# A change to a kernel

A Trainium2 kernel in raw Bass. Each change is traced through the code before it is run; then its result is given, and at the end why.

## The inputs

From the reference program:

~~~python
D_MODEL = 1024
BATCH = 1
SEQ = 1024
DEPTH = 1
DEC_BATCH = 8
DEC_SEQ = 8
PAST_LEN = 2048
PAGE_SIZE = 128
H_ATT = 8
DH_ATT = 64
H_IDX = 8
D_IDX = 64
TOPK_MAX = 256
Q_BLOCK = 128
LRU_W = 512
LRU_BLOCKS = 8
LRU_BS = LRU_W // LRU_BLOCKS
CONV_W = 4
LRU_C = 8.0
H_MEM = 4
DH_MEM = 128
N_MEM = 256
D_FF = 2816
N_BRANCH = 3
EPS = 1e-6
IN_SIZES = (H_ATT * DH_ATT, H_ATT * DH_ATT, H_ATT * DH_ATT, H_IDX * D_IDX, D_IDX, H_IDX,
            LRU_W, LRU_W, H_MEM * DH_MEM, N_BRANCH * D_MODEL)
D_IN = sum(IN_SIZES)
kernel_name = "hybrid_dsa_rglru_memxattn_macaron_step"
~~~

The reference program's inputs, by name, type and shape:

~~~text
x_prompt: float32 [1, 1024, 1024]
x_sample: float32 [8, 8, 1024]
cache_k: float32 [1, 160, 128, 8, 64]
cache_v: float32 [1, 160, 128, 8, 64]
cache_kidx: float32 [1, 160, 128, 64]
page_table: int32 [8, 16]
cache_mem_k: float32 [1, 8, 256, 4, 128]
cache_mem_v: float32 [1, 8, 256, 4, 128]
state_conv: float32 [1, 8, 3, 512]
state_h: float32 [1, 8, 512]
mem_prompt: float32 [1, 256, 1024]
norm_ffn1_g: float32 [1, 1024]
w_ffn1_in: float32 [1, 1024, 5632]
w_ffn1_out: float32 [1, 2816, 1024]
norm_mix_g: float32 [1, 1024]
w_in: float32 [1, 1024, 6728]
q_norm_g: float32 [1, 64]
k_norm_g: float32 [1, 64]
w_attn_o: float32 [1, 512, 1024]
conv_w: float32 [1, 4, 512]
conv_b: float32 [1, 512]
lru_wa: float32 [1, 8, 64, 64]
lru_ba: float32 [1, 512]
lru_wi: float32 [1, 8, 64, 64]
lru_bi: float32 [1, 512]
lru_lambda: float32 [1, 512]
w_lru_o: float32 [1, 512, 1024]
norm_mem_g: float32 [1, 1024]
w_mem_kv: float32 [1, 1024, 1024]
mem_q_norm_g: float32 [1, 128]
mem_k_norm_g: float32 [1, 128]
w_mem_o: float32 [1, 512, 1024]
w_out: float32 [1, 1024, 1024]
norm_ffn2_g: float32 [1, 1024]
w_ffn2_in: float32 [1, 1024, 5632]
w_ffn2_out: float32 [1, 2816, 1024]
~~~

## The kernel

This version passes the check below. Parts that the changes do not touch are left out, as marked.

~~~python
from contextlib import ExitStack, contextmanager
import numpy as np
import concourse.bass as bass
from concourse import mybir
F32 = mybir.dt.float32
F32R = mybir.dt.float32r
BF16 = mybir.dt.bfloat16
I32 = mybir.dt.int32
ALU = mybir.AluOpType
ACT = mybir.ActivationFunctionType
AX = mybir.AxisListType
P = 128
SEQ = 1024
DEC_B = 8
DEC_T = 8
NS = DEC_B * DEC_T
NT = SEQ + NS
D = 1024
KT = D // P
D_FF = 2816
H = 8
DH = 64
HD = H * DH
# ... lines 24 to 29 left out
N_MEM = 256
# ... lines 31 to 34 left out
TAKEN = -3e38
# ... lines 36 to 57 left out
    def sem(name):
        given.append(nc.alloc_semaphore(name=name))
        return given[-1]
# ... lines 61 to 65 left out
AT_C = AT_W + 9 * 4096
# ... lines 67 to 69 left out
AT_B = AT_END - 14592
def transposes_pe(pe, nc, jobs, ident, bank, ready, evicted, done):
    for n, job in enumerate(jobs):
        for sem, value in job["needs"]:
# ... lines 74 to 82 left out
def transposes_evict(eng, copy, jobs, which, bank, done, evicted):
    for n, job in enumerate(jobs):
        if n % 2 != which:
            continue
# ... lines 87 to 97 left out
class Operands:
# ... lines 99 to 104 left out
    def __init__(self, sem, mem, bank, bank_t, x, gain, ones, ident, tag, first_bank, small, hi_order=HI_ORDER, lo_order=LO_ORDER):
        self.bank, self.bank_t, self.x, self.gain, self.ones, self.ident = bank, bank_t, x, gain, ones, ident
# ... lines 107 to 114 left out
        self.root = mem.at(f"op_root{tag}", [P, 9], F32, small)
# ... lines 116 to 122 left out
    def act_table(self, act):
        act.wait_ge(self.eps_set, 1)
        act.activation(self.root[:, 8:9], self.eps[:, 0:1], ACT.Sqrt)
    def act_root(self, act, s, squares):
# ... lines 127 to 129 left out
        out = act.activation(self.root[:, first:full], squares[:, first:full], ACT.Sqrt, bias=self.eps[:, 0:1],
                             scale=1.0 / D)
        if last > full:
            out = act.activation(self.root[0:NS, full:last], squares[0:NS, full:last], ACT.Sqrt,
                                 bias=self.eps[0:NS, 0:1], scale=1.0 / D)
        out.then_inc(self.rooted, 1)
    def dve_invert(self, dve, s):
# ... lines 137 to 139 left out
        out = dve.reciprocal(self.root[:, first:full], self.root[:, first:full])
        if last > full:
            out = dve.reciprocal(self.root[0:NS, full:last], self.root[0:NS, full:last])
        out.then_inc(self.inverted, 1)
    def dve_diag(self, dve, s, tiles=None):
# ... lines 145 to 148 left out
        for t in tiles or range(first, last):
            w = TT[t][1]
            dve.tensor_scalar(self.diag[0:w, t - first, 0:w], self.ident[0:w, 0:w], self.root[0:w, t:t + 1], None,
# ... lines 152 to 235 left out
class Feed:
# ... lines 237 to 239 left out
    def __init__(self, sem, mem, bank, bank_t, ops, x, raw, w_hi, w_lo, w_in, w_out, tag, start=FIRST, turned=0):
        self.bank, self.bank_t, self.ops, self.x = bank, bank_t, ops, x
        self.start, self.turned = start, turned
# ... lines 243 to 313 left out
    def high_part(self, act, p):
# ... lines 315 to 330 left out
        act.copy(self.ring_hi[(p + self.turned) % self.RING], self.source(p)).then_inc(self.high, 1)
    def low_part(self, pool, p):
        pool.wait_ge(self.high, p + 1)
        pool.tensor_tensor(self.ring_lo[(p + self.turned) % self.RING], self.source(p), self.ring_hi[(p + self.turned) % self.RING].bitcast(F32),
                           ALU.subtract).then_inc(self.low, 1)
    def out_low_part(self, dve, i, n):
        p = PIECES * i + 2 * OPS + n
        dve.wait_ge(self.high, p + 1)
        dve.tensor_tensor(self.ring_lo[(p + self.turned) % self.RING], self.source(p), self.ring_hi[(p + self.turned) % self.RING].bitcast(F32),
                          ALU.subtract).then_inc(self.low_out, 1)
    def last_low_part(self, dve, i, t):
        p = PIECES * i + OPS * t + A22
        if i < self.ROUNDS:
            dve.wait_ge(self.high, p + 1)
            dve.tensor_tensor(self.ring_lo[(p + self.turned) % self.RING], self.source(p),
                              self.ring_hi[(p + self.turned) % self.RING].bitcast(F32),
# ... lines 347 to 376 left out
    def product(self, pe, g, n):
# ... lines 378 to 396 left out
        hi, lo = self.ring_hi[(p + self.turned) % self.RING], self.ring_lo[(p + self.turned) % self.RING]
# ... lines 398 to 400 left out
    def down(self, pe, i, hooks, after=None):
# ... lines 402 to 405 left out
        def part(j, c, r, start, stop):
            p = PIECES * i + 14 + 2 * (j // 4) + r
            hi, lo = self.ring_hi[(p + self.turned) % self.RING], self.ring_lo[(p + self.turned) % self.RING]
# ... lines 409 to 468 left out
    def on_act(self, act, hooks, first_highs):
        for i in range(self.ROUNDS):
# ... lines 471 to 500 left out
            if turn:
# ... lines 502 to 507 left out
                continue
# ... lines 509 to 537 left out
    def add(self, dve, i, j):
# ... lines 539 to 546 left out
        dve.scalar_tensor_tensor(to, self.bank_t[:, b:b + 2, 0:w], 0.5, to, ALU.mult, ALU.add).then_inc(self.x_added, 1)
# ... lines 548 to 666 left out
def decoder_step(nc, I, O):
    ctx = ExitStack()
    with ctx:
        mem = Memory(nc)
        bank_t = ctx.enter_context(nc.psum_tensor("bank", [P, 8, 512], F32))
        bank = [bank_t[:, b, :] for b in range(8)]
# ... lines 673 to 681 left out
        ident16 = mem.at("ident16", [P, P], BF16, AT_C + 1536)
# ... lines 683 to 689 left out
        bias = mem.at("bias", [P, 36 * P], BF16, AT_B)
# ... lines 691 to 697 left out
        with phase(nc) as sem:
            ops1 = Operands(sem, mem, bank, bank_t, x, column("g_ffn1", 0, KT), ones, ident, "_ffn1", 7, AT_C + 3808)
            feed1 = Feed(sem, mem, bank, bank_t, ops1, x, raw, w_hi, w_lo, I["w_ffn1_in"][0], I["w_ffn1_out"][0],
                         "_ffn1")
            (set_sp, set_between, set_pool, set_boxes, set_pe_hooks, set_act, set_act_hooks, set_dve,
             set_dve_hooks, set_first_highs) = setup_and_feed(nc, sem, mem, bank, feed1, x, ident, ones, ones_half, ident16, par, misc, I)
# ... lines 704 to 707 left out
            mix_sp, mix_pool, mix_pe, mix_act, mix_dve, mix_next, last_values = mixing_inputs(
                nc, sem, mem, bank, feed1, norm_mix, x, x_kept, h_hi, h_lo, raw, w_hi, w_lo, ident, I, O, scratch,
                bias, bias_s, rep, misc, column, m_hi, m_lo)
# ... lines 711 to 752 left out
        rq = mem.at("rq", [P, 8, 12], F32, AT_B - 512)
        with phase(nc) as sem:
            kh_sp, kh_pool, kh_pe, kh_act, kh_dve, kh_after = keys_and_heads(
                nc, sem, mem, bank, ident, ones, column, raw, w_hi, w_lo, qT, kT, qmT, mkT, mv, rq, I, O, scratch,
                mix_next, m_hi, m_lo, last_values)
            ops2 = Operands(sem, mem, bank, bank_t, x, column("g_ffn2", 0, KT), ones, ident, "_ffn2", 6, AT_C + 3904,
                            PLAIN_ORDER, PLAIN_ORDER)
            feed2 = Feed(sem, mem, bank, bank_t, ops2, x, raw, w_hi, w_lo, I["w_ffn2_in"][0], I["w_ffn2_out"][0],
# ... lines 761 to 763 left out
            att_sp, att_pool, att_pe, att_act, att_dve, att_prefetch, att_stack = attention(
                nc, sem, mem, bank, bank_t, ident, ident16, qT, kT, qmT, mkT, mv, rq, bias, bias_s, rep, I, O, mg_tail,
# ... lines 766 to 813 left out
def setup_and_feed(nc, sem, mem, bank, feed, x, ident, ones, ones_half, ident16, par, misc, I):
# ... lines 815 to 831 left out
    turned = sem("turned")
# ... lines 833 to 842 left out
    jobs = []
    for t, (t0, w) in enumerate(TT):
        for half in range(2):
            jobs.append(dict(
# ... lines 847 to 850 left out
    jobs[0]["needs"].append((made, 3))
    jobs.insert(8, dict(src=[prow[:, :]], dst=par[:, :], psum=lambda b: b[:, 0:N_ROWS],
# ... lines 853 to 856 left out
    def turn(pe, n):
        job = jobs[n]
# ... lines 859 to 867 left out
        mm.then_inc(turned, 1)
    def evict(eng, copy, n):
        job = jobs[n]
        eng.wait_ge(turned, n + 1)
        copy(job["dst"], job["psum"](slot(n))).then_inc(evicted if n < 9 else late_evicted, 1)
    def square(act, t):
# ... lines 874 to 878 left out
        act.activation(junk, xin[t][0:w, :].rearrange("p (k n) -> p k n", k=KT), ACT.Square,
                       accum_out=ssq[0:w, t:t + 1]).then_inc(squared, 1)
# ... lines 881 to 893 left out
    def on_pool(pool):
        pool.memset(ident[:, :], 0.0).then_inc(cleared, 1)
        pool.memset(ident16[:, :], 0.0).then_inc(cleared, 1)
        pool.memset(ones[:, :], 1.0).then_inc(made, 1)
        pool.wait_ge(cleared, 2)
        for m in (ident, ident16):
# ... lines 900 to 983 left out
    def constants(dve):
# ... lines 985 to 990 left out
        for e in range(2):
            dve.tensor_copy(misc["spread"][DH:DH + H, e * NS:(e + 1) * NS].rearrange("p (h t) -> p h t", h=H),
                            ident[DH:DH + H, DH:DH + H].unsqueeze(2).to_broadcast([H, H, DEC_T]))
# ... lines 994 to 1001 left out
def results(nc, sem, mem, bank, feed, x, ident, O):
    early = mem.at("rows_early", [P, D], F32, AT_A + 13312)
    rows = mem.at("rows", [P, 5, D], F32, AT_H)
    turned, evicted = sem("y_turned"), [sem("y_evicted_act"), sem("y_evicted_dve")]
# ... lines 1006 to 1014 left out
    def turn(pe, b, t, half):
# ... lines 1016 to 1018 left out
        mm.then_inc(turned, 1)
# ... lines 1020 to 1026 left out
    def late_evicted(eng, m):
        if by[m]:
            eng.wait_ge(evicted[1], sum(by[:m + 1]))
        else:
            eng.wait_ge(evicted[0], N0 + m + 1 - sum(by[:m + 1]))
    def late_turn(pe, m):
        for before in range(m - 1, -1, -1):
# ... lines 1034 to 1047 left out
    def act_hooks(act, i, t, n):
        if t == 0 and n == 2 and FROM <= i < FROM + N0:
# ... lines 1050 to 1052 left out
            act.wait_ge(turned, i - FROM + 1)
            act.copy(early[:, half * 512:(half + 1) * 512], bank[2][:, :]).then_inc(evicted[0], 1)
    def late_evict(eng, copy, m, me):
        t, half = LATE[m]
        w = TT[t][1]
        if by[m] == me:
            eng.wait_ge(turned, N0 + m + 1)
# ... lines 1060 to 1081 left out
class NormBehind:
# ... lines 1083 to 1146 left out
    def act_root(self, act, c):
# ... lines 1148 to 1150 left out
        act.activation(self.rs[:, t0:t0 + w], self.bank[c][:, 0:w], ACT.Sqrt, bias=self.eps[:, 0:1],
                       scale=1.0 / D).then_inc(self.rooted, 1)
# ... lines 1153 to 1203 left out
class Indexer:
    def __init__(self):
        self.order = [2, 3, 4, 5, 6, 7, "S"]
        window = {2: (15, 19), 3: (20, 27), 4: (29, 38), 5: (41, 53), 6: (55, 69), 7: (71, 87)}
        self.jobs = []
        self.slots = {}
        self.of_block = {}
        for i in self.order[:-1]:
            keys = (i + 1) * P
            mine = [(i, h, k0, min(512, keys - k0)) for h in range(H) for k0 in range(0, keys, 512)]
            a, b = window[i]
            self.of_block[i] = range(len(self.jobs), len(self.jobs) + len(mine))
            for n, job in enumerate(mine):
                self.slots.setdefault(a + n * (b - a) // len(mine), []).append(len(self.jobs))
                self.jobs.append(job)
# ... lines 1219 to 1224 left out
def bias_at(i):
    return i * (i + 1) // 2 * P
def mixing_inputs(nc, sem, mem, bank, feed, norm, x, x_kept, h_hi, h_lo, raw, w_hi, w_lo, ident, I, O, scratch, bias, bias_s, rep, misc, column, m_hi, m_lo):
# ... lines 1228 to 1255 left out
    qi_s = place("qi_s", [P, DEC_B, 2, H, DEC_T], F32, 2 * DEC_B * NS * 4)
    qi = place("qi", [P, 4, NT], F32, 4 * NT * 4)
    S = place("S", [P, 2, SEQ], F32, 2 * SEQ * 4)
# ... lines 1259 to 1261 left out
    kk_lo = place("kk_lo", [P, SEQ], F32R, SEQ * 4)
    qq = place("qq", [P, H, P], F32R, H * P * 4)
    kw_rows = place("kw_rows", [P, 9, DH + H], F32, 9 * (DH + H) * 4)
# ... lines 1265 to 1315 left out
    qq_by = qq[:, :, :].rearrange("p (j e) c -> p e j c", e=2)
# ... lines 1317 to 1499 left out
    def on_pe(pe):
# ... lines 1501 to 1510 left out
        def sample_dots(job):
            b = job % DEC_B
            pe.wait_ge(kx_copied, job + 1)
            if job == 0:
                pe.wait_ge(qi_placed, 2 * H)
# ... lines 1516 to 1541 left out
        def prompt_dots(m):
            i, h, k0, w = ix.jobs[m]
# ... lines 1544 to 1550 left out
            pe.matmul(out, qq[:, h, :], kk_hi[:, k0:k0 + w], start=True, stop=False)
            pe.matmul(out, qq[:, h, :], kk_lo[:, k0:k0 + w], start=False, stop=True).then_inc(dots, 1)
        def turn_v(n):
            j = units[n][1]
            pe.wait_ge(evicted, 3 * (n + 1))
            if j == 0:
                pe.wait_ge(relued, len(ix.jobs))
# ... lines 1558 to 1601 left out
        for q, (n, c) in enumerate(order):
# ... lines 1603 to 1620 left out
            if n == EARLY and c == 0:
# ... lines 1622 to 1627 left out
                pe.matmul(bank[7][:, 0:NS], misc["spread"][DH:DH + H, :],
                          kw[DH:DH + H, SEQ:NT], start=True, stop=True).then_inc(kw_turned, 1)
# ... lines 1630 to 1657 left out
    def on_act(act):
# ... lines 1659 to 1678 left out
        def evict(q):
# ... lines 1680 to 1703 left out
            elif kind == "v":
                if j == 0 and c == 0:
                    act.wait_ge(summed, len(ix.jobs))
# ... lines 1707 to 1716 left out
        def lru_sigmoids(j):
# ... lines 1718 to 1720 left out
            for m in range(6):
# ... lines 1722 to 1724 left out
                act.activation((gr, ig)[g][:, t0:t0 + w], bank[6 + m % 2][:, 0:w], ACT.Sigmoid,
                               bias=column(("ba", "bi")[g], j)).then_inc(gated, 1)
            act.wait_ge(lam, 2)
            act.wait_ge(gated, 6 * j + 6)
            act.activation(pw[:, :], gr[:, :], ACT.Exp, scale=sp4[:, 7, j:j + 1]).then_inc(powers, 1)
            act.activation(th[:, :], gr[:, :], ACT.Tanh, scale=sp4[:, 6, j:j + 1]).then_inc(powers, 1)
# ... lines 1731 to 1733 left out
        def memory_square(t):
# ... lines 1735 to 1738 left out
            act.activation(xp[:, 0:D], m_in(t), ACT.Square, accum_out=m_sum[:, t:t + 1]).then_inc(m_squared, 1)
        def memory_root():
            act.wait_ge(m_squared, 2)
            act.activation(m_sum[:, 2:4], m_sum[:, 0:2], ACT.Sqrt, bias=norm.eps[:, 0:1], scale=1.0 / D
                           ).then_inc(m_rooted, 1)
        def memory_scale():
            act.wait_ge(m_inverted, 1)
            for t in range(2):
                act.activation(m_in(t), m_in(t), ACT.Copy, scale=m_sum[:, 4 + t:5 + t]).then_inc(m_scaled, 1)
        def memory_high(g):
            act.wait_ge(m_turned, g + 1)
            for k in range(2):
                act.activation(m_hi[:, 2 * g + k, :], bank[6 + g % 2][:, k * N_MEM:(k + 1) * N_MEM], ACT.Copy,
                               scale=column("g_mem", 2 * g + k)).then_inc(m_high, 1)
# ... lines 1753 to 1772 left out
        for q, (n, c) in enumerate(order):
# ... lines 1774 to 1781 left out
            if n == EARLY and c == 0:
                for t, (a, rows) in enumerate(TT):
                    act.wait_ge(kw_turned, t + 1)
                    act.copy(kw_rows[0:rows, t, :], bank[3 + t % 4][0:rows, 0:DH + H]).then_inc(kw_copied, 1)
# ... lines 1786 to 1814 left out
            for m in ix.slots.get(q, []):
                w2 = ix.jobs[m][3]
# ... lines 1817 to 1820 left out
                i = ix.jobs[m][0]
                if m == ix.of_block[i][-1] and i < 7:
                    stack_high(i + 1)
            if (n, c) == (6, 0):
                act.wait_ge(lam, 1)
                act.activation(sp4[:, 1, :], sp4[:, 0, :], ACT.Exp, scale=-1.0).then_inc(lam1, 1)
# ... lines 1827 to 1853 left out
    def on_dve(dve):
# ... lines 1855 to 1861 left out
        scale = H ** -0.5 * DH ** -0.5
# ... lines 1863 to 1865 left out
        dve.tensor_scalar(kw_rows[:, 0:8, DH:DH + H], kw_rows[:, 0:8, DH:DH + H], scale, None,
# ... lines 1867 to 1869 left out
        for b in range(DEC_B):
            for e in range(2):
                rows = slice(e * NS, (e + 1) * NS)
                dve.scalar_tensor_tensor(wsel[rows, b, e, 8 * b:8 * b + 8], bank[7][rows, 8 * b:8 * b + 8], scale,
                                         misc["t8"][rows, :], ALU.mult, ALU.mult).then_inc(wsel_made, 1)
        for i in range(2):
            if i:
                dve.memset(bias[:, bias_at(i):bias_at(i) + i * P], 0.0)
            dve.tensor_copy(bias[:, bias_at(i) + i * P:bias_at(i + 1)], cb16[:, :])
        dve.wait_ge(kk_high, 1)
        dve.tensor_copy(kk_hi[DH:P, :], kk_hi[0:DH, :]).then_inc(kk_low, 1)
        for e in range(2):
            dve.tensor_tensor(kk_lo[e * DH:(e + 1) * DH, :], kw[0:DH, 0:SEQ], kk_hi[0:DH, :].bitcast(F32),
# ... lines 1883 to 1892 left out
        for h in range(H):
# ... lines 1894 to 1958 left out
        def scan(j):
            dve.wait_ge(driven, 2 * j + 2)
            a0 = pw[:, SEQ:NT].rearrange("p (b t) -> p b t", b=DEC_B)[:, :, 0]
            b0 = ig[:, SEQ:NT].rearrange("p (b t) -> p b t", b=DEC_B)[:, :, 0]
            then(dve.tensor_tensor(h0a[:, :], a0, par_columns(column("h0", 0, 32), j), ALU.mult))
            then(dve.tensor_tensor(b0, b0, h0a[:, :], ALU.add))
# ... lines 1965 to 1990 left out
        def add_head(i, m):
            _, h, k0, w = ix.jobs[m]
            dst = S[:, (i + 1) % 2, k0:k0 + w]
# ... lines 1994 to 1997 left out
            else:
                dve.wait_ge(summed, m - (ix.of_block[i][-1] + 1 - ix.of_block[i][0]) // H + 1)
# ... lines 2000 to 2017 left out
        for at_p, p in enumerate(ix.order):
# ... lines 2019 to 2022 left out
            for r_ in range(rounds):
# ... lines 2024 to 2027 left out
                after(dve.match_replace(scores, top8[0:rows, :], scores, TAKEN))
# ... lines 2029 to 2033 left out
            dst = bias_s[:, :] if p == "S" else bias[:, bias_at(p):bias_at(p + 1)]
            after(dve.tensor_scalar(dst, scores, BARRED * 1.25, BIG, ALU.is_gt, ALU.mult))
        dve.memset(rep[:, DEC_B * NS:DEC_B * NS + 16], 0.0)
        for b in range(DEC_B):
            dve.tensor_scalar(rep[:, b * NS:(b + 1) * NS].rearrange("p (h t) -> p h t", h=H),
                              t8[0:NS, :].unsqueeze(1).to_broadcast([NS, H, DEC_T]), b8[:, 8 * b:8 * b + 1], None,
                              ALU.mult)
    return on_sp, on_pool, on_pe, on_act, on_dve, (N + 2) % 3, last_values
def keys_and_heads(nc, sem, mem, bank, ident, ones, column, raw, w_hi, w_lo, qT, kT, qmT, mkT, mv, rq, I, O, scratch, first_slot, m_hi, m_lo, last_values):
# ... lines 2043 to 2136 left out
    def on_pe(pe):
        def w(which, u):
            return lambda k: which[:, place_of(u), k * P:(k + 1) * P]
        def keys(u):
# ... lines 2141 to 2186 left out
        keys(0)
        keys(1)
# ... lines 2189 to 2191 left out
        for u in range(2, 4):
            keys(u)
# ... lines 2194 to 2230 left out
    def on_act(act, first_stack):
# ... lines 2232 to 2275 left out
        for c, (t0, w_) in enumerate(CH):
            act.activation(ks[:, t0:t0 + w_], bank[c][0:KR, 0:w_], ACT.Sqrt, bias=eps[0:KR, 0:1]
# ... lines 2278 to 2296 left out
        for g in range(2):
            act.activation(mk_rs[:, 2 * g:2 * g + 2, :].rearrange("p h n -> p (h n)"), bank[g][:, :],
                           ACT.Sqrt, bias=eps[:, 0:1], scale=1.0 / P).then_inc(mk_rooted, 1)
# ... lines 2300 to 2305 left out
        act.activation(qr[:, :], qs[:, SEQ:NT], ACT.Sqrt, bias=eps[0:QR, 0:1]).then_inc(q_rooted, 1)
        copy_values(0)
        act.wait_ge(q_turned, 1)
        act.activation(qt[:, 0:8, :], bank[3][:, 0:8 * QR].rearrange("p (t h) -> p t h", h=QR), ACT.Sqrt,
                       bias=eps[:, 0:1]).then_inc(qt_rooted, 1)
# ... lines 2311 to 2316 left out
    def on_dve(dve):
# ... lines 2318 to 2358 left out
        dve.reciprocal(rq[:, :, :], qt[:, 0:8, :]).then_inc(rq_made, 1)
# ... lines 2360 to 2366 left out
    after = dict(keys_normed=(k_normed, 12), first_query=(q_gained, 1),
                 queries_gained=(q_gained, 8), sample_queries=(q_normed, 8), heads_summed=(summed, N),
                 products_done=(ready, 8), mem_values=(copied, 8), mem_rows_copied=(mk_copied, 2),
                 roots_made=(rq_made, 1), even_rows_stored=(stored[0], 64), odd_rows_stored=(stored[1], 64),
# ... lines 2371 to 2374 left out
def attention_plan():
    jobs = []
    for h in range(H):
        jobs += [("att", i, h) for i in (0, 7, 1, 6, 2, 5, 3, 4)] + [("mem", h % 2 * 4 + i, h // 2) for i in range(4)]
# ... lines 2379 to 2401 left out
    n = len(jobs)
    add("queries", 0)
    add("keys", 0)
    for s in range(n + 3):
        if s < n:
            add("scores", s)
        if 0 <= s - 3:
            kind, i, h = jobs[s - 3]
            if kind == "att" and i == 4 and h % 2 == 1:
# ... lines 2411 to 2418 left out
        if 0 <= s - 1 < n:
            kind, i, h = jobs[s - 1]
            blocks = i + 1 if kind == "att" else 2
            for g in range(0, blocks, 4):
                add("turn", s - 1, g, min(4, blocks - g))
        if s < n:
            add("exp", s)
            following = s // 12 + 1
            if s % 12 == 8 and following < H:
                add("keys", following)
            for e in slots[s % 12]:
                add(e[0], s // 12, *e[1:])
            if s % 12 == 7 and following < H:
                add("queries", following)
    return jobs, plan
def attention(nc, sem, mem, bank, bank_t, ident, ident16, qT, kT, qmT, mkT, mv, rq, bias, bias_s, rep, I, O, tail, heads):
    jobs, plan = attention_plan()
    at = AT_X + 8192
    def place(name, shape, dt, size):
        nonlocal at
        t = mem.at(name, shape, dt, at)
        at += (size + 31) // 32 * 32
        assert at <= AT_B - 512, (name, at - AT_B)
        return t
    GP, KG = 4, 3
    UP, GROUPS = PAGES + 2, PAGES // GP
    kt_two = mem.at("kt_two", [P, 2, GP, 4, P], F32, AT_H + 12 * NT * 4)
    v_ring = mem.at("v_ring", [P, UP, 512], F32, AT_W)
    vp = place("vp", [P, 2, 8, P], F32, 8192)
    qq = place("q_stack", [P, SEQ], F32R, 4096)
    kk_hi = place("k_high", [P, SEQ], F32R, 4096)
    kk_lo = place("k_low", [P, SEQ], F32R, 4096)
    kt_third = place("kt_third", [P, GP, 4, P], F32, 12288)
    kt_of = [kt_two[:, 0, :, :, :], kt_two[:, 1, :, :, :], kt_third[:, :, :, :]]
    pb = place("pb", [P, 2, SEQ], F32, 8192)
    pt = place("pt", [P, 8, P], F32, 4096)
    ps = place("ps", [P, PAST + DEC_T], F32, (PAST + DEC_T) * 4)
    pts = place("pts", [P, (PAGES + 1) * NS + 16], F32, ((PAGES + 1) * NS + 16) * 4)
    qbd = place("qbd", [P, DEC_B * NS + 16], F32, 2048 + 64)
    qbd4 = qbd[:, 0:DEC_B * NS].rearrange("p (b j n) -> p b j n", b=DEC_B, j=4)
    qmbd = place("qmbd", [P, DEC_B, 4, 32], F32, 4096)
    o_sb = place("o_sb", [P, 8, P], F32, 4096)
    o_m = place("o_m", [P, 4, P], F32, 2048)
    os_ = place("os", [P, P], F32, P * 4)
    om_ = place("om", [32, 512], F32, 2048)
    vn = place("vn", [DEC_T, 512], F32, 2048)
    mks = place("mks", [P, 4, N_MEM], F32, 4096)
    pm = mem.at("pm", [32, N_MEM], F32, AT_C + 2208)
    ptm = mem.at("ptm", [P, 2, 32], F32, AT_C + 2208 + 1024)
    stats = place("stats", [P, 16], F32, 64)
    nm, rsum, rinv, top = stats[:, 0:4], stats[:, 4:8], stats[:, 8:12], stats[:, 12:16]
    st = mem.at("st", [P, 8], F32, AT_C + 3552)
    table = mem.at("table2", [1, DEC_B * PAGES], I32, AT_C + 3584)
    turn_bank = [bank[4], bank[7]]
    table_in = sem("table_in")
    vp_in = [sem("vp_in0"), sem("vp_in1")]
    q_high, q_low, k_high, k_low = sem("stack_q_high"), sem("stack_q_low"), sem("stack_k_high"), sem("stack_k_low")
    k_in = [sem(f"k_in{i}") for i in range(KG)]
    mk_in = sem("mk_in")
    v_in = [sem(f"v_in{i}") for i in range(3)]
    vn_in = sem("vn_in")
# ... lines 2480 to 2485 stand in the diff
    used5, freed5 = sem("used5"), sem("freed5")
    tail_clear = sem("tail_clear")
    s_max, s_exp, s_inv, s_norm = sem("s_max"), sem("s_exp"), sem("s_inv"), sem("s_norm")
    m_max, m_exp, m_inv, m_norm = sem("m_max"), sem("m_exp"), sem("m_inv"), sem("m_norm")
    turn_of = {entry: turn for entry, turn in plan if turn is not None}
    use_of = {}
    for entry, _ in plan:
        if entry[0] in ("sc", "msc", "pv", "mpv"):
            use_of[entry] = len(use_of)
    last_of = {}
    for s_, job_ in enumerate(jobs):
        last_of[job_[0], job_[2] if job_[0] == "att" else s_ // 12] = s_
    def kept(s):
        what, i, h = jobs[s]
        if what == "att":
            return o_sb[:, i, h % 2 * DH:(h % 2 + 1) * DH]
        return o_m[:, i % 4, :]
    def root(s):
# ... lines 2504 to 2509 stand in the diff
        blocks = jobs[s][1] + 1 if jobs[s][0] == "att" else 2
        g = (blocks - 1) // 4 * 4
        return turn_of[("turn", s, g, blocks - g)]
    def turns_of(s):
        blocks = jobs[s][1] + 1 if jobs[s][0] == "att" else 2
        return [turn_of[("turn", s, g, min(4, blocks - g))] for g in range(0, blocks, 4)]
    def evict(eng, copy, me, entry, turn):
        if turn is None or turn % 2 != me:
            return
        b = turn_bank[me]
        eng.wait_ge(turned, turn + 1)
        kind = entry[0]
        if kind == "turn":
            _, s, g, w = entry
            if s >= 1:
                eng.wait_ge(valued, s)
            copy(pt[:, g:g + w, :], b[:, 0:w * P].rearrange("p (g n) -> p g n", n=P)).then_inc(evicted[me], 1)
        elif kind == "oturn":
            _, s, g = entry
            what, i, h = jobs[s]
            dst = qT[:, h // 2, g * 512:(g + 1) * 512] if what == "att" else qmT[:, h, (i - 3) * P:(i + 1) * P]
            copy(dst, b).then_inc(evicted[me], 1)
        elif kind == "pt":
            _, b_, g = entry
            if b_ >= 1:
                eng.wait_ge(used5, use_of[("pv", b_ - 1)] + 1)
            if g < 4:
                copy(pts[:, 4 * g * NS:(4 * g + 4) * NS].rearrange("p (g j c) -> p g j c", g=4, j=4),
                     b.rearrange("p (g j c) -> p g j c", g=4, j=4)[:, :, :, 0:16]).then_inc(evicted[me], 1)
            else:
                eng.wait_ge(tail_clear, 1)
                copy(pts[0:DEC_T, PAGES * NS:(PAGES + 1) * NS].rearrange("p (j c) -> p j c", j=4),
                     b[0:DEC_T, 0:P].rearrange("p (j c) -> p j c", j=4)[:, :, 0:16]).then_inc(evicted[me], 1)
        elif kind == "mpt":
            if entry[1] >= 1:
                eng.wait_ge(used5, use_of[("mpv", entry[1] - 1)] + 1)
            copy(ptm[:, :, :], b[:, 0:64].rearrange("p (g n) -> p g n", g=2)).then_inc(evicted[me], 1)
        elif kind == "ot":
            b_ = entry[1]
            for e in range(2):
                r, at = slice(e * DH, (e + 1) * DH), SEQ + 8 * b_
                src = b[r, 0:P].rearrange("p (j c) -> p j c", c=32)[:, :, 8 * e:8 * e + DEC_T]
# ... lines 2552 to 2557 left out
    def after_heads(eng, name):
        eng.wait_ge(*heads[name])
# ... lines 2560 to 2577 left out
    def on_sp(sp):
        v_rows = O["new_v_prompt"][0, 0].rearrange("(t p) h d -> p t (h d)", p=P)
        def values_of(j):
            if j == 0:
                after_heads(sp, "heads_summed")
            if j >= 2:
                sp.wait_ge(valued, last_of["att", 2 * j - 3] + 1)
# ... lines 2585 to 2595 left out
        for b in range(DEC_B):
# ... lines 2597 to 2606 left out
            else:
                after_heads(sp, "products_done")
            for v in range(UP):
# ... lines 2610 to 2614 left out
                    src = I["cache_mem_v"][0][b].rearrange("(t p) h d -> t p (h d)", p=P)[v - PAGES]
                sp.dma_start(v_ring[:, v, :], src).then_inc(v_in[v // 8], 16)
                if v == 0:
                    if b == 0:
                        after_heads(sp, "even_rows_stored")
                        after_heads(sp, "odd_rows_stored")
                    sp.dma_start(vn[:, :], O["new_v_sample"][0][b].rearrange("t h d -> t (h d)")
                                 ).then_inc(vn_in, 16)
            if b == 0:
                after_heads(sp, "mem_stored")
                sp.dma_start(mks[:, :, :], I["cache_mem_k"][0][b]).then_inc(mk_in, 16)
            keys_of(b, GROUPS - 1, pages)
    def on_pool(pool):
        after_heads(pool, "sample_queries")
        pool.memset(qbd[:, :], 0.0).then_inc(built0, 1)
        pool.memset(qmbd[:, :, :, :], 0.0).then_inc(built0, 1)
        pool.wait_ge(built0, 2)
        for j in range(4):
            for e in range(2):
                h = 2 * j + e
                r = slice(e * DH, (e + 1) * DH)
                if h:
                    pool.wait_ge(built, h)
                pool.tensor_copy(qbd4[r, :, j, e * 8:e * 8 + 8],
                                 qT[r, j, SEQ:NT].rearrange("p (b t) -> p b t", b=DEC_B)).then_inc(built, 1)
        pool.wait_ge(built, H)
        for h in range(H_MEM):
            pool.tensor_copy(qmbd[:, :, h, h * 8:h * 8 + 8],
                             qmT[:, h, SEQ:NT].rearrange("p (b t) -> p b t", b=DEC_B)).then_inc(built, 1)
    def on_pe(pe):
        after_heads(pe, "mem_rows_copied")
        after_heads(pe, "sample_queries")
        for entry, turn in plan:
            kind, s = entry[0], entry[1]
            if kind == "merge":
                tail.pe(pe, s)
            if turn is not None and turn >= 2:
                wait_turn(pe, turn - 2)
            if turn == 1 or kind == "values" and s == 0:
                after_heads(pe, "mem_values")
            tb = turn_bank[turn % 2] if turn is not None else None
            if kind == "scores":
# ... lines 2657 to 2663 stand in the diff
                    mm = pe.matmul(bank[b0][:, 0:N_MEM], qmT[:, h, i * P:(i + 1) * P], mkT[:, h, :],
                                   start=True, stop=True)
                else:
                    keys = (i + 1) * P
                    if i == 0:
                        pe.wait_ge(k_low, 2 * (h + 1))
                        pe.wait_ge(q_low, h + 1)
                    for c, k0 in enumerate(range(0, keys, 512)):
# ... lines 2672 to 2680 stand in the diff
                pe.wait_ge(exped, s + 1)
                for q in range(w):
                    mm = pe.transpose(tb[:, q * P:(q + 1) * P], pb[:, s % 2, (g + q) * P:(g + q + 1) * P],
                                      ident[:, :])
                mm.then_inc(turned, 1)
            elif kind == "values":
                what, i, h = jobs[s]
                for t in turns_of(s):
                    wait_turn(pe, t)
                if what == "att" and i == 0:
                    pe.wait_ge(vp_in[h // 2 % 2], 16 * (h // 4 + 1))
                if s >= 1:
                    pe.wait_ge(normed, s)
                if what == "att":
                    for j in range(i + 1):
                        mm = pe.matmul(bank[6][:, 0:DH], pt[:, j, :], vp[:, h // 2 % 2, j, h % 2 * DH:(h % 2 + 1) * DH],
                                       start=(j == 0), stop=(j == i))
                else:
                    for j in range(2):
                        mm = pe.matmul(bank[6][:, 0:P], pt[:, j, :], mv[:, j, h * P:(h + 1) * P],
                                       start=(j == 0), stop=(j == 1))
                mm.then_inc(valued, 1)
            elif kind == "oturn":
                pe.wait_ge(normed, s + 1)
                o = o_sb[:, 4 * entry[2]:4 * entry[2] + 4, :] if jobs[s][0] == "att" else o_m
                for q in range(4):
                    mm = pe.transpose(tb[:, q * P:(q + 1) * P], o[:, q, :], ident[:, :])
                mm.then_inc(turned, 1)
            elif kind == "sc":
                _, b, g = entry
                if use_of[entry]:
                    pe.wait_ge(freed5, use_of[entry])
                if b == 0 and g == 0:
                    pe.wait_ge(built, 12)
                w = 512 if g < 4 else DEC_T
                if g < GROUPS:
                    n = GROUPS * b + g
                    pe.wait_ge(k_in[n % KG], 16 * GP * (n // KG + 1))
                for j in range(4):
                    a = b * NS + 16 * j
                    pe.matmul(bank[5][32 * j:32 * j + 32, 0:w], rep[:, a:a + 32],
                              bias_s[:, g * 512:g * 512 + w], start=True, stop=False, tile_position=(0, 32 * j))
                for j in range(4):
                    a = (4 * b + j) * 16
                    to = bank[5][32 * j:32 * j + 32, 0:w]
                    if g < GROUPS:
                        keys = kt_of[n % KG][:, :, j, :]
                        to = to.rearrange("p (u n) -> p u n", u=GP)
                    else:
                        keys = kT[:, j, SEQ + 8 * b:SEQ + 8 * b + 8]
                    mm = pe.matmul(to, qbd[:, a:a + 32], keys, start=False, stop=True, tile_position=(0, 32 * j))
# ... lines 2732 to 2739 left out
            elif kind == "pt":
# ... lines 2741 to 2748 left out
                mm.then_inc(turned, 1)
# ... lines 2750 to 2766 left out
            elif kind == "ot":
                pe.wait_ge(s_norm, s + 1)
                pe.transpose(tb[:, 0:P], os_[:, :], ident[:, :]).then_inc(turned, 1)
            elif kind == "mpt":
# ... lines 2771 to 2773 left out
                mm.then_inc(turned, 1)
# ... lines 2775 to 2779 left out
                    mm = pe.matmul(bank[5][0:32, :], ptm[:, j, :], v_ring[:, PAGES + j, :], start=(j == 0),
                                   stop=(j == 1))
                mm.then_inc(used5, 1)
            elif kind == "mot":
                pe.wait_ge(m_norm, s + 1)
                for j in range(4):
                    mm = pe.transpose(tb[:, j * 32:(j + 1) * 32], om_[:, j * P:(j + 1) * P], ident[0:32, 0:32])
                mm.then_inc(turned, 1)
    def halves(h):
        e = h % 2
        return h // 2, slice(e * DH, (e + 1) * DH), slice((1 - e) * DH, (2 - e) * DH)
    def queries_high(act, h):
        j, rows, _ = halves(h)
        if h:
            act.wait_ge(scored, last_of["att", h - 1] + 1)
        if h == 1:
            after_heads(act, "queries_gained")
        act.copy(qq[rows, :], qT[rows, j, 0:SEQ]).then_inc(q_high, 1)
    def keys_high(act, h):
        j, rows, other = halves(h)
        act.copy(kk_hi[rows, :], kT[rows, j, 0:SEQ]).then_inc(k_high, 1)
        act.copy(kk_hi[other, :], kT[rows, j, 0:SEQ]).then_inc(k_high, 1)
    def first_stack(act):
        after_heads(act, "keys_normed")
        after_heads(act, "first_query")
        queries_high(act, 0)
        keys_high(act, 0)
    def on_act(act):
        for entry, turn in plan:
            kind, s = entry[0], entry[1]
            if kind == "merge":
                tail.act(act, s)
            if kind == "queries" and s > 0:
                queries_high(act, s)
            if kind == "keys" and s > 0:
                keys_high(act, s)
            evict(act, act.copy, 0, entry, turn)
            if kind == "exp":
                what, i, h = jobs[s]
                b0 = 2 * (s % 2)
                keys = (i + 1) * P if what == "att" else N_MEM
                act.wait_ge(maxed, s + 1)
                if s >= 2:
# ... lines 2823 to 2828 stand in the diff
            elif kind == "sc":
                _, b, g = entry
                w = 512 if g < 4 else DEC_T
                act.wait_ge(used5, use_of[entry] + 1)
                if b >= 1:
                    act.wait_ge(turned, turn_of[("pt", b - 1, 4)] + 1)
                act.copy(ps[:, g * 512:g * 512 + w], bank[5][:, 0:w]).then_inc(freed5, 1)
            elif kind == "soft":
                act.wait_ge(s_max, s + 1)
                if s >= 1:
                    act.wait_ge(s_inv, s)
                act.activation(ps[:, :], ps[:, :], ACT.Exp, bias=st[:, 0:1], accum_out=st[:, 1:2]).then_inc(s_exp, 1)
            elif kind == "msc":
                act.wait_ge(m_max, s + 1)
                if s >= 1:
                    act.wait_ge(turned, turn_of[("mpt", s - 1)] + 1)
                act.activation(pm[:, :], bank[5][0:32, 0:N_MEM], ACT.Exp, bias=st[0:32, 3:4],
                               accum_out=st[0:32, 4:5]).then_inc(m_exp, 1)
                act.wait_ge(m_exp, s + 1)
                act.sem_inc(freed5, 1)
    def on_dve(dve):
        def stack_low(h):
            j, rows, other = halves(h)
            dve.wait_ge(q_high, h + 1)
            dve.tensor_tensor(qq[other, :], qT[rows, j, 0:SEQ], qq[rows, :].bitcast(F32),
                              ALU.subtract).then_inc(q_low, 1)
            dve.wait_ge(k_high, 2 * h + 1)
            dve.tensor_tensor(kk_lo[rows, :], kT[rows, j, 0:SEQ], kk_hi[rows, :].bitcast(F32),
                              ALU.subtract).then_inc(k_low, 1)
# ... lines 2858 to 2863 stand in the diff
                tail.dve(dve, s)
            if kind == "keys":
                stack_low(s)
                if s == 0:
                    dve.memset(pts[:, PAGES * NS:(PAGES + 1) * NS + 16], 0.0).then_inc(tail_clear, 1)
            evict(dve, dve.tensor_copy, 1, entry, turn)
            if kind == "scores":
                what, i, h = jobs[s]
                b0 = 2 * (s % 2)
                keys = (i + 1) * P if what == "att" else N_MEM
# ... lines 2874 to 2882 stand in the diff
                what, i, h = jobs[s]
                w = DH if what == "att" else P
                dve.wait_ge(exped, s + 1)
                dve.reciprocal(rinv[:, s % 4:s % 4 + 1], rsum[:, s % 4:s % 4 + 1]).then_inc(inverted, 1)
                dve.wait_ge(valued, s + 1)
                dve.wait_ge(inverted, s + 1)
                if what == "att" and h >= 2 and h % 2 == 0 and i == 0:
                    dve.wait_ge(turned, turn_of[("oturn", last_of["att", h - 1], 1)] + 1)
                if what == "mem" and i % 4 == 0 and s >= 12:
                    dve.wait_ge(turned, turn_of[("oturn", last_of["mem", s // 12 - 1], 0)] + 1)
                if s == 0:
                    after_heads(dve, "even_rows_stored")
                    after_heads(dve, "odd_rows_stored")
                dve.tensor_scalar(kept(s), bank[6][:, 0:w], rinv[:, s % 4:s % 4 + 1], None, ALU.mult
                                  ).then_inc(normed, 1)
            elif kind == "smax":
                dve.wait_ge(freed5, use_of[("sc", s, 4)] + 1)
                if s >= 1:
                    dve.wait_ge(s_exp, s)
                dve.tensor_reduce(st[:, 0:1], ps[:, :], AX.X, ALU.max, negate=True).then_inc(s_max, 1)
            elif kind == "msc":
                dve.wait_ge(used5, use_of[entry] + 1)
                dve.tensor_reduce(st[0:32, 3:4], bank[5][0:32, 0:N_MEM], AX.X, ALU.max,
                                  negate=True).then_inc(m_max, 1)
            elif kind == "pv":
                dve.wait_ge(s_exp, s + 1)
                dve.reciprocal(st[:, 2:3], st[:, 1:2]).then_inc(s_inv, 1)
                dve.wait_ge(s_inv, s + 1)
                dve.wait_ge(used5, use_of[entry] + 1)
                if s >= 1:
                    dve.wait_ge(turned, turn_of[("ot", s - 1)] + 1)
                dve.tensor_scalar(os_[:, :], bank[5][:, 0:P], st[:, 2:3], None, ALU.mult).then_inc(s_norm, 1)
                dve.wait_ge(s_norm, s + 1)
                dve.sem_inc(freed5, 1)
            elif kind == "mpv":
                dve.wait_ge(m_exp, s + 1)
                dve.reciprocal(st[0:32, 5:6], st[0:32, 4:5]).then_inc(m_inv, 1)
                dve.wait_ge(m_inv, s + 1)
                dve.wait_ge(used5, use_of[entry] + 1)
                if s >= 1:
                    dve.wait_ge(turned, turn_of[("mot", s - 1)] + 1)
                dve.tensor_scalar(om_[:, :], bank[5][0:32, :], st[0:32, 5:6], None, ALU.mult).then_inc(m_norm, 1)
                dve.wait_ge(m_norm, s + 1)
# ... lines 2926 to 2932 stand in the diff
        before_last_exped=(exped, len(jobs) - 1), exped=(exped, len(jobs)), valued=(valued, len(jobs)),
        turned=(turned, n_turns), act_evicted=(evicted[0], (n_turns + 1) // 2), dve_evicted=(evicted[1], n_turns // 2)))
    return on_sp, on_pool, on_pe, on_act, on_dve, prefetch, first_stack
EARLY_PRODUCTS = 2
def merge(nc, sem, mem, bank, feed, x, raw, w_hi, w_lo, qT, qmT, x_kept, I, scratch):
    FOUR = 4 * NT * 4
    LATE = AT_X + 8192 + 45056
    o_hi = [mem.at(f"mo_hi{br}", [P, 4, NT], F32R, at) for br, at in enumerate((AT_H + 3 * FOUR, AT_A, AT_H))]
    o_lo = [mem.at(f"mo_lo{br}", [P, 4, NT], F32R, at) for br, at in enumerate((LATE, LATE + FOUR, AT_H + FOUR))]
    oy = mem.at("oy", [P, 4, NT], F32, AT_X + 16384)
    gate = mem.at("gate", [P, 2, NT], F32, LATE + 2 * FOUR)
    gated = mem.at("gated", [P, 2, CW], F32, LATE + 2 * FOUR + 2 * NT * 4)
    m = mem.at("m", [P, KT, NT], F32, AT_X)
    m_hi = mem.at("m_hi2", [P, KT, NT], F32R, AT_A)
    m_lo = mem.at("m_lo2", [P, KT, NT], F32R, AT_H + 2 * FOUR)
    x2 = mem.at("x2", [P, 4, 576], F32, AT_A + 2 * FOUR)
    WIDE = [(0, 512), (512, 288), (800, 288)]
    sq = [mem.at(f"mg_sq{c}", [P, w], F32, AT_A + at) for c, ((_, w), at) in enumerate(zip(WIDE, (62976, 65024, 66176)))]
    branches = [("w_lru_o", oy), ("w_attn_o", qT), ("w_mem_o", qmT)]
    gate_of = [1, 0, 2]
    order = [1, 3, 5, 0, 2, 4]
    of_attention = {}
    def after_attention(eng, name):
        eng.wait_ge(*of_attention[name])
    loaded = [sem(f"mg_loaded{i}") for i in range(3)]
    high, low, ready = sem("mg_high"), sem("mg_low"), sem("mg_ready")
    y_in, gate_in = sem("y_in"), [sem("gate_in0"), sem("gate_in1")]
    o_high, o_low = sem("o_high"), sem("o_low")
    taken, added = sem("mg_taken"), sem("mg_added")
    m_high, m_low, done = sem("m_high"), sem("m_low"), sem("wo_done")
    x_in = [sem(f"x_in{i}") for i in range(4)]
    w_out = I["w_out"][0].rearrange("(k p) n -> p k n", p=P)
    N1, N2 = 12, 2 * KT
    N = N1 + N2
    ITEMS = 6 * N1
    def ready_after(n):
        return 6 * (n + 1) if n < N1 else ITEMS + last_of[n - N1] + 1
    ops = feed.ops
    squared, added_squares, summed = sem("mg_squared"), sem("mg_added_squares"), sem("mg_summed")
    SPREAD = 6
    ss = [mem.at(f"mg_ss{s}", [P, 2 * w], F32, AT_A + at) for s, ((_, w), at) in enumerate(zip(HV, (56064, 44032)))]
    outs = [(j, 0) for j in range(KT)] + [(j, c) for j in range(KT) for c in (1, 2)]
    unit_of = [j + (KT if c else 0) for j, c in outs]
    last_of = [max(i for i, u_ in enumerate(unit_of) if u_ == u) for u in range(N2)]
    def on_sp(sp):
# ... lines 2978 to 2985 left out
        after_attention(sp, "keys_scored")
# ... lines 2987 to 2990 left out
        for n in range(N):
            if n >= 3:
                sp.wait_ge(low, n - 2)
            if n >= N1:
# ... lines 2995 to 3001 left out
                if u >= 4:
                    sp.wait_ge(done, last_of[u - 4] + 1)
                t0, w = HV[late]
                sp.dma_start(x2[:, u % 4, 0:2 * w], x_kept[:, j, t0:t0 + 2 * w]).then_inc(x_in[u % 4], 16)
                continue
# ... lines 3007 to 3027 left out
    def branch_product(pe, q):
# ... lines 3029 to 3033 left out
        if q in (2, 3, 4, 5):
            after_attention(pe, ("values_freed", "before_last_exped", "exped", "act_evicted")[q - 2])
# ... lines 3036 to 3174 left out
    def on_dve(dve):
        def split(br):
            if br == 1:
                after_attention(dve, "turned")
# ... lines 3179 to 3285 left out
OUTS = [("y_prompt", (1, SEQ, D)), ("y_sample", (DEC_B, DEC_T, D)), ("new_k_prompt", (1, 1, SEQ, H, DH)),
        ("new_v_prompt", (1, 1, SEQ, H, DH)), ("new_kidx_prompt", (1, 1, SEQ, DH)),
        ("new_mem_k_prompt", (1, 1, N_MEM, H_MEM, P)), ("new_mem_v_prompt", (1, 1, N_MEM, H_MEM, P)),
        ("new_conv_prompt", (1, 1, 3, LRU_W)), ("new_h_prompt", (1, 1, LRU_W)),
        ("new_k_sample", (1, DEC_B, DEC_T, H, DH)), ("new_v_sample", (1, DEC_B, DEC_T, H, DH)),
# ... lines 3291 to 3301 left out
    I = {name: nc.dram_tensor(f"in_{name}", a.shape, mybir.dt.from_np(a.dtype), kind="ExternalInput").ap()
         for name, a in arrays.items()}
# ... lines 3304 to 3307 left out
~~~

## The check

Each version is built for the chip and then run in the instruction-level simulator with its race detector on. The run must end, and the outputs must be finite and agree with the reference within bounds. A version can fail by a data race, a semaphore race, a deadlock, NaN or inf, wrong values, a read of memory that it has not written, or a refusal by the build. The simulator fills memory that was never written with NaN and refuses most reads of bytes that still belong to an earlier tile.

## Change 1, to the kernel above

~~~diff
--- before.py
+++ after.py
@@ -2480,6 +2480,7 @@
     built0, built = sem("qbd_zero"), sem("qbd_built")
     scored, topped, maxed = sem("scored"), sem("topped"), sem("maxed")
     exped, inverted = sem("exped"), sem("inverted")
+    root_negated = sem("root_negated")
     valued, normed = sem("valued"), sem("normed")
     turned = sem("turned2")
     evicted = [sem("turn_act"), sem("turn_dve")]
@@ -2504,6 +2505,8 @@
         what, i, h = jobs[s]
         at_h = h if what == "att" else H + h
         return rq[:, i, at_h:at_h + 1]
+    def scores_read(s):
+        return (maxed, s + 1) if jobs[s][0] == "att" else (exped, s + 1)
     def wait_turn(eng, turn):
         eng.wait_ge(evicted[turn % 2], turn // 2 + 1)
     def last_turn(s):
@@ -2657,7 +2660,7 @@
                 what, i, h = jobs[s]
                 b0 = 2 * (s % 2)
                 if s >= 2:
-                    pe.wait_ge(exped, s - 1)
+                    pe.wait_ge(*scores_read(s - 2))
                 if what == "mem":
                     if s == 8:
                         after_heads(pe, "queries_gained")
@@ -2672,9 +2675,7 @@
                         w = min(512, keys - k0)
                         out = bank[b0 + c][:, 0:w]
                         pe.matmul(out, qq[:, i * P:(i + 1) * P], kk_hi[:, k0:k0 + w], start=True, stop=False)
-                        pe.matmul(out, qq[:, i * P:(i + 1) * P], kk_lo[:, k0:k0 + w], start=False, stop=False)
-                        mm = pe.matmul(out, ident16[:, :], bias[:, bias_at(i) + k0:bias_at(i) + k0 + w], start=False,
-                                       stop=True)
+                        mm = pe.matmul(out, qq[:, i * P:(i + 1) * P], kk_lo[:, k0:k0 + w], start=False, stop=True)
                 mm.then_inc(scored, 1)
             elif kind == "turn":
                 _, s, g, w = entry
@@ -2823,6 +2824,10 @@
                     act.wait_ge(turned, last_turn(s - 2) + 1)
                 if s >= 4:
                     act.wait_ge(inverted, s - 3)
+                if what == "att":
+                    act.activation(pb[:, s % 2, 0:keys], pb[:, s % 2, 0:keys], ACT.Exp, bias=nm[:, s % 4:s % 4 + 1],
+                                   scale=-1.0, accum_out=rsum[:, s % 4:s % 4 + 1]).then_inc(exped, 1)
+                    continue
                 act.activation(pb[:, s % 2, 0:keys], bank_t[:, b0:b0 + 2, :].rearrange("p b n -> p (b n)")[:, 0:keys],
                                ACT.Exp, bias=nm[:, s % 4:s % 4 + 1], scale=root(s),
                                accum_out=rsum[:, s % 4:s % 4 + 1]).then_inc(exped, 1)
@@ -2858,6 +2863,8 @@
             dve.wait_ge(k_high, 2 * h + 2)
             dve.tensor_tensor(kk_lo[other, :], kT[rows, j, 0:SEQ], kk_hi[rows, :].bitcast(F32),
                               ALU.subtract).then_inc(k_low, 1)
+        after_heads(dve, "roots_made")
+        dve.tensor_scalar(rq[:, :, 0:H], rq[:, :, 0:H], -1.0, None, ALU.mult).then_inc(root_negated, 1)
         for entry, turn in plan:
             kind, s = entry[0], entry[1]
             if kind == "merge":
@@ -2874,9 +2881,18 @@
                 dve.wait_ge(scored, s + 1)
                 if s >= 4:
                     dve.wait_ge(exped, s - 3)
+                if what == "att":
+                    if s == 0:
+                        dve.wait_ge(root_negated, 1)
+                    if s >= 2:
+                        dve.wait_ge(turned, last_turn(s - 2) + 1)
+                    dve.tensor_tensor_reduce(pb[:, s % 2, 0:keys], bank_t[:, b0:b0 + 2, :].rearrange(
+                        "p b n -> p (b n)")[:, 0:keys], bias[:, bias_at(i):bias_at(i) + keys], root(s),
+                        -TAKEN, ALU.add, ALU.min, nm[:, s % 4:s % 4 + 1]).then_inc(maxed, 1)
+                    continue
                 dve.tensor_reduce(top[:, s % 4:s % 4 + 1], bank_t[:, b0:b0 + 2, :].rearrange(
                     "p b n -> p (b n)")[:, 0:keys], AX.X, ALU.max, negate=True).then_inc(topped, 1)
-                dve.wait_ge(topped, s + 1)
+                dve.wait_ge(topped, sum(job_[0] == "mem" for job_ in jobs[:s + 1]))
                 dve.tensor_tensor(nm[:, s % 4:s % 4 + 1], top[:, s % 4:s % 4 + 1], root(s),
                                   ALU.mult).then_inc(maxed, 1)
             elif kind == "values":
@@ -2926,7 +2942,7 @@
                 dve.sem_inc(freed5, 1)
     n_turns = sum(turn is not None for _, turn in plan)
     tail.bind(dict(
-        keys_scored=(scored, last_of["att", H - 1] + 1),
+        keys_scored=(maxed, last_of["att", H - 1] + 1),
         pages_used=(used5, use_of[("sc", DEC_B - 1, GROUPS)] + 1),
         values_used=(used5, use_of[("mpv", DEC_B - 1)] + 1),
         values_freed=(freed5, use_of[("mpv", DEC_B - 1)] + 1),
~~~

### Trace

1. Hunks, in order.
- Semaphore `root_negated` is new.
- `scores_read(s)` is new: `(maxed, s+1)` for "att", `(exped, s+1)` for "mem".
- PE "scores": the wait for reuse of banks `b0`, `b0+1` goes from `exped >= s-1` to `scores_read(s-2)`.
- PE: the `ident16` by `bias` matmul goes; the `kk_lo` matmul takes `stop=True`.
- ACT "exp": an att job runs Exp in place on `pb[:, s%2, 0:keys]`, scale -1.0, bias `nm`, sum into `rsum`, then `continue`.
- DVE, before the plan loop: wait on `roots_made`, then negate `rq[:, :, 0:H]`.
- DVE "scores": an att job runs `tensor_tensor_reduce` from PSUM and `bias` into `pb` and `nm`, increments `maxed`, then `continue`. A mem job waits on `topped` for a count of mem jobs.
- `tail.bind`: `keys_scored` moves from `scored` to `maxed`.

2. Arithmetic. Before, PSUM held q·k + bias, `nm` was -max·root, and ACT made exp(root·psum + nm). Now pb = (psum + bias)·(-root) and nm = min(pb) = -max(root·(psum + bias)), since the root is a reciprocal of a square root and so positive. ACT makes exp(-pb + nm) = exp(root·(psum + bias) - max). This is the same function. The start value `-TAKEN` is 3e38, finite in fp32 and above any pb, so min ignores it. The one extra rounding of the product is fp32-sized, beside sums that were already rounded with the bias included.

3. Does negating the roots reach other readers? `root(s)` uses column h (0..7) for att and H+h (8..11) for mem. The negation covers 0:8 only, so mem roots keep their sign. Printed readers of att roots were the DVE multiply and the ACT scale; both att uses now go through `tensor_tensor_reduce`. Each att root is negated once, before the loop. This closes.

4. Order of the negation. `after_heads(dve, "roots_made")` is `rq_made >= 1`, put on `dve.reciprocal(rq...)`, so the same-engine read after write has a semaphore. At s = 0 `dve.wait_ge(root_negated, 1)` comes before the first pointer read; the Trainium skill's VectorE page warns that such a read by the very next op is stale without one. Job 0 is ("att", 0, 0), so the wait is executed. ACT reads mem roots only after `maxed >= 9`, and on bytes that the negation leaves alone.

5. Bank reuse. Jobs per head: 8 att (0..7), then 4 mem (8..11). At s = 2 PE waits `maxed >= 1`: DVE has finished reading banks 0,1 of job 0. At s = 9 it waits `maxed >= 8` (job 7 att). At s = 10 job 8 is mem: `exped >= 9`, ACT's PSUM read is over. At s = 12 job 10 is mem: `exped >= 11`; at s = 14 job 12 is att: `maxed >= 13`. Could ACT still read a bank under an att job? The `continue` comes before the PSUM activation, so no. For mem jobs `exped` implies `maxed`, since ACT waits `maxed >= s+1`. No collision.

6. `pb` slot s%2. DVE now writes it before ACT does. Its previous readers are PE's transposes of job s-2 and its previous writer ACT's exp of s-2. For s >= 2 DVE waits `turned >= last_turn(s-2)+1`; PE's "turn" waits `exped >= s-1` for that job, so both are covered. This also holds where s-2 is mem (s = 12, slot 0, job 10). ACT's in-place read follows `maxed >= s+1`. A mem job with an att predecessor (s = 8, job 6) keeps ACT's old `turned` wait. PE reads after `exped >= s+1`. Closed.

7. Can the new `turned` wait lock? In the plan, step s gives scores(s), then turn(s-1), then exp(s). At scores(s) the turns of s-2 were planned in step s-1. They need exp(s-2), planned in step s-2, and evictions of turns two back, which DVE and ACT have already issued in plan order. PE's own scores(s) comes after turn(s-2), so `scored >= s+1` already implies it. No cycle.

8. Small columns. `nm[s%4]`: DVE waits `exped >= s-3`, so ACT has read job s-4's value. `rsum` keeps `inverted >= s-3`. `top` is written only by mem jobs. Topped counts: s = 8 → 1, s = 11 → 4, s = 20 → 5. The wait is `sum(... jobs[:s+1])`, giving 1, 4, 5, equal to the increments made. The old `s+1` would have hung; the change removes that. A reused `top` column was last read by a multiply that incremented `maxed`, observed through `exped`.

9. Stacks. `keys_high(act, h)` has no wait of its own against PE reading `kk_hi`. It sits after exp of step 8; ACT there has met `maxed >= 9`, and DVE issues that only after `scored >= 9`, so job 7's matmuls are done. `queries_high` waits on `scored` explicitly. `kk_lo` follows through `k_high`. The chain survives.

10. Life of `bias`. PE no longer reads it here; DVE does, as late as the last att job of head 7, s = 91. The merge's SP loads wait on `keys_scored`, now `maxed >= 92`, which covers the DVE read of `bias` and, through `scored`, the PE reads of the stacks. `maxed` rises once per job in order, mem included, so 92 is met. The final bank waits in merge use `exped` at n-1 and n, and the last four jobs are mem. Their meaning is unchanged.

11. Contents of `bias`. For i = 0, columns 0:128 come from `cb16`; for i = 1, a memset and `cb16`; for i = 2..7, `bias_at(p):bias_at(p+1)` is written by `tensor_scalar`. 36 blocks fill the tile. The new read spans `bias_at(i)` plus (i+1)·128, all written, and in an earlier phase.

12. Operands. in0 is fp32 PSUM, in1 bf16 SBUF: one tensor input from PSUM, as the skill's PSUM page permits. The output `pb` is SBUF fp32, so the PSUM write rule is not involved. The scale is a [P,1] fp32 pointer and the start an immediate. Everything starts at partition 0, so there is no quadrant mismatch. in0 covers 0:keys, at most 1024 = two banks, only columns that PE wrote: at i = 4, keys 640, c = 0 writes 512 and c = 1 writes 128. Whether the builder takes a pointer for the scale is not stated in the Trainium skill; that stays a small risk.

13. Accumulation group. `start=True` on hi, `start=False, stop=True` on lo, per bank: still a full group, and `mm` is bound by the lo matmul, so `scored` rises on the last write.

14. First writes of `pb`. It lies at AT_X+40960, 8192 bytes. DVE now writes slots 0 and 1 at jobs 0 and 1, earlier than ACT did. The placements of the keys-and-heads buffers are left out. DVE has by then passed `rq_made` (through ACT's `qt_rooted`), `k_high`, `q_high` and `scored >= 1`. ACT's former write was held by no storage wait in the printed lines either; the printed waits on row storage guard `o_sb` and `vn`. What remains is ACT work between its first stack and exp 0, in lines left out.

15. Weighing. No printed line shows a fault. The riskiest access is the early DVE write of `pb`, closed for s >= 2 by `dve.wait_ge(turned, last_turn(s - 2) + 1)`, with the first two slots resting on unprinted placements. Next comes the pointer scale of `tensor_tensor_reduce`. The forecast is a pass.

Verdict before the run: it passes the check (chance of passing: 74 in 100).

### Result

The version passed the check. It also gave the right result on a Trainium2 chip.

## Why change 1 passed

A near version failed with a data race:

~~~text
RaceCondition: Single-core race (core 0)
WRITE(gate_143_22470) without proper synchronization with prior op READ(bias_18_66) which is DVE instruction #2392, but this WRITE is only synchronized with DVE instructions through #2390. The current op is SDMA packets on HWDGE queue of SP (qSPDynamicHW) engines 0,1,2,3,4,5,6,7,8,9,10,11,12,13,14,15 (#594 on engine 0).
[cut]
~~~

From that version to this one:

~~~diff
--- before.py
+++ after.py
@@ -2943,5 +2943,5 @@
     n_turns = sum(turn is not None for _, turn in plan)
     tail.bind(dict(
-        keys_scored=(scored, last_of["att", H - 1] + 1),
+        keys_scored=(maxed, last_of["att", H - 1] + 1),
         pages_used=(used5, use_of[("sc", DEC_B - 1, GROUPS)] + 1),
         values_used=(used5, use_of[("mpv", DEC_B - 1)] + 1),
~~~

The easiest place to break was the end of life of `bias`. Change 1 takes the last att reads of `bias` off PE's `ident16` matmul and gives them to DVE's `tensor_tensor_reduce`. The merge's `gate` lies in bytes that `bias` still holds, and its SP DMA sits behind `after_attention(sp, "keys_scored")`. The last att job is s = 91.

With `(scored, 92)`, SP learns that PE's score matmuls are done. Once PE no longer reads `bias`, that says nothing about the DVE read that waits on the same count. The near version's message says this: the write of `gate` against a read of `bias` by DVE #2392, with DVE known only through #2390. #2392 is likely job 90's `tensor_tensor_reduce`; the message names no job.

With `(maxed, last_of["att", H - 1] + 1)`, the increment sits on the reading instruction itself. `maxed` rises once per job in order, so 92 means that this read is over. DVE issued it after `scored >= 92`, so the PE reads of the stacks stay covered.

The deciding rule comes from the code and the message: a release must cover the last reader's completion. Before change 1 that reader was PE, so `scored` was enough.

The trace in hindsight. Step 10 decided it: it moved the last `bias` reader to DVE at s = 91 and closed the reuse with `maxed >= 92`, the one line in which the near version differs. Step 15 ranked the early `pb` write as riskiest, where the near run shows the `bias` release as a place that does break.

The pass settles the open doubts of steps 12 and 14 for the build and the simulator: the pointer scale is accepted, and the first `pb` writes raise no race. Step 14 rested on left-out placements and ACT lines. Step 2's claim that 3e38 lies above any `pb` rested on mask constants that are not printed. The right result on the chip is reported for this version; the near version's chip run is not run.

To carry over. When a change moves the last read of a buffer from one engine to another, check every later reuse of those bytes and see that its wait counts the new reader's completion, not the old reader's.
